# FFN gate/up and down stages: a seventh Strassen-style pair, weight sums added by DMA, previous block's down products interleaved with gate/up, and SBUF slots redistributed

A Trainium2 kernel in Tile, reviewed for correctness before it was run.

## The reference

~~~python
import jax, jax.numpy as jnp
from jax import lax
import numpy as np
D_MODEL = 2048
BATCH = 1
SEQ = 256
DEPTH = 1
GLA_HEADS = 4
GLA_DK = D_MODEL // 16
GLA_DV = D_MODEL // 8
GLA_GATE_RANK = 16
GLA_GATE_TAU = 16.0
GLA_CHUNK = 64
CONV_WIDTH = 4
NSA_HEADS = 8
NSA_KV_HEADS = 2
NSA_GROUP = NSA_HEADS // NSA_KV_HEADS
NSA_HEAD_DIM = 128
CMP_BLOCK = 32
CMP_STRIDE = 16
CMP_HIDDEN = 128
SEL_BLOCK = 64
SEL_TOPK = 16
WINDOW = 512
Q_BLOCK = 128
D_FF = -(-8 * D_MODEL // (3 * 256)) * 256
EPS = 1e-6
NEG = -1e30
GLA_QK = GLA_HEADS * GLA_DK
GLA_VW = GLA_HEADS * GLA_DV
GLA_QKV = 2 * GLA_QK + GLA_VW
NSA_QW = NSA_HEADS * NSA_HEAD_DIM
NSA_KVW = NSA_KV_HEADS * NSA_HEAD_DIM
MIX_WIDTH = GLA_VW + NSA_QW
PROJ_SIZES = (GLA_QKV, GLA_GATE_RANK, GLA_VW, NSA_QW, NSA_KVW, NSA_KVW, NSA_KVW, NSA_KVW, NSA_KVW, NSA_KVW, 3 * NSA_HEADS)
PROJ_WIDTH = sum(PROJ_SIZES)
kernel_name = 'hybrid_gla_nsa_block'
def rms_norm(u, g):
    uf = u.astype(jnp.float32)
    y = uf * lax.rsqrt(jnp.mean(uf * uf, axis=-1, keepdims=True) + EPS)
    return (y * g.astype(jnp.float32)).astype(u.dtype)
def causal_short_conv(u, w):
    s = u.shape[1]
    up = jnp.pad(u, ((0, 0), (CONV_WIDTH - 1, 0), (0, 0)))
    return sum(up[:, i:i + s] * w[i] for i in range(CONV_WIDTH))
def gla_mixer(q, k, v, gate_lr, out_gate, gate_w2, gate_b, norm_g):
    b_, s, _ = q.shape
    h, c = GLA_HEADS, GLA_CHUNK
    n_chunks = s // c
    log_a = jax.nn.log_sigmoid((gate_lr @ gate_w2 + gate_b).astype(jnp.float32)) / GLA_GATE_TAU
    def chunks(u, d):
        return u.reshape(b_, n_chunks, c, h, d).transpose(1, 0, 3, 2, 4)
    qc = chunks(q.astype(jnp.float32) * GLA_DK ** -0.5, GLA_DK)
    kc = chunks(k.astype(jnp.float32), GLA_DK)
    vc = chunks(v.astype(jnp.float32), GLA_DV)
    gc = chunks(log_a, GLA_DK)
    causal = jnp.tril(jnp.ones((c, c), dtype=bool))[:, :, None]
    def step(state, inp):
        qi, ki, vi, gi = inp
        b = jnp.cumsum(gi, axis=2)
        o_inter = jnp.einsum('bhtd,bhde->bhte', qi * jnp.exp(b), state)
        decay = jnp.exp(jnp.where(causal, b[:, :, :, None, :] - b[:, :, None, :, :], -jnp.inf))
        scores = jnp.einsum('bhtd,bhsd,bhtsd->bhts', qi, ki, decay)
        o_intra = jnp.einsum('bhts,bhse->bhte', scores, vi)
        b_last = b[:, :, -1:, :]
        state = (jnp.exp(b_last[:, :, 0, :])[..., None] * state
                 + jnp.einsum('bhsd,bhse->bhde', ki * jnp.exp(b_last - b), vi))
        return state, o_inter + o_intra
    state0 = jnp.zeros((b_, h, GLA_DK, GLA_DV), jnp.float32)
    _, o = lax.scan(step, state0, (qc, kc, vc, gc))
    o = o.transpose(1, 0, 3, 2, 4).reshape(b_, s, h, GLA_DV)
    o = rms_norm(o, norm_g) * jax.nn.silu(out_gate.astype(jnp.float32)).reshape(b_, s, h, GLA_DV)
    return o.reshape(b_, s, GLA_VW).astype(q.dtype)
def nsa_mixer(q, kc_raw, vc_raw, ks_raw, vs_raw, kw_raw, vw_raw, gate_logits,
              q_g, kc_g, ks_g, kw_g, k_pos, k_w1, k_w2, v_pos, v_w1, v_w2):
    b_, s, _ = q.shape
    hk, g, dh = NSA_KV_HEADS, NSA_GROUP, NSA_HEAD_DIM
    n_cmp = (s - CMP_BLOCK) // CMP_STRIDE + 1
    n_sel_blocks = s // SEL_BLOCK
    n_sel = min(SEL_TOPK, n_sel_blocks)
    scale = dh ** -0.5
    def heads(u, n):
        return u.reshape(b_, s, n, dh).transpose(0, 2, 1, 3)
    qh = rms_norm(heads(q, NSA_HEADS), q_g).reshape(b_, hk, g, s, dh)
    cmp_idx = jnp.arange(n_cmp)[:, None] * CMP_STRIDE + jnp.arange(CMP_BLOCK)[None, :]
    def compress(u, pos, w1, w2):
        blocks = u[:, :, cmp_idx] + pos
        flat = blocks.reshape(b_, hk, n_cmp, CMP_BLOCK * dh)
        return jax.nn.silu(flat @ w1) @ w2
    k_cmp = rms_norm(compress(heads(kc_raw, hk), k_pos, k_w1, k_w2), kc_g)
    v_cmp = compress(heads(vc_raw, hk), v_pos, v_w1, v_w2)
    cmp_end = jnp.arange(n_cmp) * CMP_STRIDE + CMP_BLOCK - 1
    c_start = jnp.arange(n_cmp)[:, None] * CMP_STRIDE
    s_start = jnp.arange(n_sel_blocks)[None, :] * SEL_BLOCK
    overlap = jnp.clip(jnp.minimum(c_start + CMP_BLOCK, s_start + SEL_BLOCK)
                       - jnp.maximum(c_start, s_start), 0, None).astype(jnp.float32) / CMP_STRIDE
    k_sel = rms_norm(heads(ks_raw, hk), ks_g).reshape(b_, hk, n_sel_blocks, SEL_BLOCK, dh)
    v_sel = heads(vs_raw, hk).reshape(b_, hk, n_sel_blocks, SEL_BLOCK, dh)
    win_pad = ((0, 0), (0, 0), (WINDOW, 0), (0, 0))
    k_win = jnp.pad(rms_norm(heads(kw_raw, hk), kw_g), win_pad)
    v_win = jnp.pad(heads(vw_raw, hk), win_pad)
    gates = jax.nn.sigmoid(gate_logits.astype(jnp.float32)).reshape(b_, s, hk, g, 3).transpose(0, 2, 3, 1, 4)
    gather_blocks = jax.vmap(jax.vmap(lambda blk, ix: blk[ix]))
    sel_offsets = jnp.arange(SEL_BLOCK)
    win_offsets = jnp.arange(WINDOW + Q_BLOCK)
    sel_ids = jnp.arange(n_sel_blocks)
    def query_block(s0):
        t = s0 + jnp.arange(Q_BLOCK)
        qb = lax.dynamic_slice_in_dim(qh, s0, Q_BLOCK, axis=3)
        sc = jnp.einsum('bhgqd,bhnd->bhgqn', qb, k_cmp).astype(jnp.float32) * scale
        mc = cmp_end[None, :] <= t[:, None]
        pc = jax.nn.softmax(jnp.where(mc, sc, NEG), axis=-1) * mc
        o_cmp = jnp.einsum('bhgqn,bhnd->bhgqd', pc.astype(v_cmp.dtype), v_cmp)
        imp = jnp.einsum('bhgqn,nj->bhqj', pc, overlap)
        jt = (t // SEL_BLOCK)[:, None]
        forced = (sel_ids == 0) | (sel_ids == jt) | (sel_ids == jt - 1)
        imp = jnp.where(sel_ids > jt, -jnp.inf, jnp.where(forced, jnp.inf, imp))
        _, idx = lax.top_k(imp, n_sel)
        ks = gather_blocks(k_sel, idx).reshape(b_, hk, Q_BLOCK, n_sel * SEL_BLOCK, dh)
        vs = gather_blocks(v_sel, idx).reshape(b_, hk, Q_BLOCK, n_sel * SEL_BLOCK, dh)
        kpos = (idx[..., None] * SEL_BLOCK + sel_offsets).reshape(b_, hk, Q_BLOCK, n_sel * SEL_BLOCK)
        ms = (kpos <= t[:, None])[:, :, None]
        ss = jnp.einsum('bhgqd,bhqkd->bhgqk', qb, ks).astype(jnp.float32) * scale
        ps = jax.nn.softmax(jnp.where(ms, ss, NEG), axis=-1)
        o_sel = jnp.einsum('bhgqk,bhqkd->bhgqd', ps.astype(vs.dtype), vs)
        kwb = lax.dynamic_slice_in_dim(k_win, s0, WINDOW + Q_BLOCK, axis=2)
        vwb = lax.dynamic_slice_in_dim(v_win, s0, WINDOW + Q_BLOCK, axis=2)
        wpos = s0 - WINDOW + win_offsets
        dist = t[:, None] - wpos[None, :]
        mw = (wpos[None, :] >= 0) & (dist >= 0) & (dist < WINDOW)
        sw = jnp.einsum('bhgqd,bhkd->bhgqk', qb, kwb).astype(jnp.float32) * scale
        pw = jax.nn.softmax(jnp.where(mw, sw, NEG), axis=-1)
        o_win = jnp.einsum('bhgqk,bhkd->bhgqd', pw.astype(vwb.dtype), vwb)
        gb = lax.dynamic_slice_in_dim(gates, s0, Q_BLOCK, axis=3)
        return gb[..., 0:1] * o_cmp + gb[..., 1:2] * o_sel + gb[..., 2:3] * o_win
    n_blocks = s // Q_BLOCK
    out = lax.map(query_block, jnp.arange(n_blocks) * Q_BLOCK)
    out = out.transpose(1, 0, 4, 2, 3, 5).reshape(b_, s, NSA_QW)
    return out.astype(q.dtype)
def hybrid_layer(x, attn_norm_g, w_in, gla_conv_w, gla_gate_w2, gla_gate_b, gla_norm_g,
                 nsa_q_norm_g, nsa_kc_norm_g, nsa_ks_norm_g, nsa_kw_norm_g,
                 cmp_k_pos, cmp_k_w1, cmp_k_w2, cmp_v_pos, cmp_v_w1, cmp_v_w2,
                 w_out, ffn_norm_g, w_gate, w_up, w_down):
    n = rms_norm(x, attn_norm_g)
    proj = n @ w_in
    offsets = np.cumsum(PROJ_SIZES)[:-1].tolist()
    (g_qkv, g_lr, g_out, nq, kc, vc, ks, vs, kw, vw, ng) = jnp.split(proj, offsets, axis=-1)
    g_qkv = jax.nn.silu(causal_short_conv(g_qkv, gla_conv_w))
    gq, gk, gv = jnp.split(g_qkv, [GLA_QK, 2 * GLA_QK], axis=-1)
    gla_out = gla_mixer(gq, gk, gv, g_lr, g_out, gla_gate_w2, gla_gate_b, gla_norm_g)
    nsa_out = nsa_mixer(nq, kc, vc, ks, vs, kw, vw, ng,
                        nsa_q_norm_g, nsa_kc_norm_g, nsa_ks_norm_g, nsa_kw_norm_g,
                        cmp_k_pos, cmp_k_w1, cmp_k_w2, cmp_v_pos, cmp_v_w1, cmp_v_w2)
    h = x + jnp.concatenate([gla_out, nsa_out], axis=-1) @ w_out
    m = rms_norm(h, ffn_norm_g)
    return h + (jax.nn.silu(m @ w_gate) * (m @ w_up)) @ w_down
def setup_inputs(seed: int = 0) -> dict:
    key = jax.random.key(seed)
    ks = jax.random.split(key, 22)
    def dense(k, shape, fan_in):
        return jax.random.normal(k, shape, jnp.float32) * fan_in ** -0.5
    def gain(k, d):
        return 1.0 + 0.02 * jax.random.normal(k, (DEPTH, d), jnp.float32)
    dh = NSA_HEAD_DIM
    return {
        'x': jax.random.normal(ks[0], (BATCH, SEQ, D_MODEL), jnp.float32),
        'attn_norm_g': gain(ks[1], D_MODEL),
        'w_in': dense(ks[2], (DEPTH, D_MODEL, PROJ_WIDTH), D_MODEL),
        'gla_conv_w': dense(ks[3], (DEPTH, CONV_WIDTH, GLA_QKV), CONV_WIDTH),
        'gla_gate_w2': dense(ks[4], (DEPTH, GLA_GATE_RANK, GLA_QK), GLA_GATE_RANK),
        'gla_gate_b': 0.02 * jax.random.normal(ks[5], (DEPTH, GLA_QK), jnp.float32),
        'gla_norm_g': gain(ks[6], GLA_DV),
        'nsa_q_norm_g': gain(ks[7], dh),
        'nsa_kc_norm_g': gain(ks[8], dh),
        'nsa_ks_norm_g': gain(ks[9], dh),
        'nsa_kw_norm_g': gain(ks[10], dh),
        'cmp_k_pos': 0.1 * jax.random.normal(ks[11], (DEPTH, CMP_BLOCK, dh), jnp.float32),
        'cmp_k_w1': dense(ks[12], (DEPTH, CMP_BLOCK * dh, CMP_HIDDEN), CMP_BLOCK * dh),
        'cmp_k_w2': dense(ks[13], (DEPTH, CMP_HIDDEN, dh), CMP_HIDDEN),
        'cmp_v_pos': 0.1 * jax.random.normal(ks[14], (DEPTH, CMP_BLOCK, dh), jnp.float32),
        'cmp_v_w1': dense(ks[15], (DEPTH, CMP_BLOCK * dh, CMP_HIDDEN), CMP_BLOCK * dh),
        'cmp_v_w2': dense(ks[16], (DEPTH, CMP_HIDDEN, dh), CMP_HIDDEN),
        'w_out': dense(ks[17], (DEPTH, MIX_WIDTH, D_MODEL), MIX_WIDTH),
        'ffn_norm_g': gain(ks[18], D_MODEL),
        'w_gate': dense(ks[19], (DEPTH, D_MODEL, D_FF), D_MODEL),
        'w_up': dense(ks[20], (DEPTH, D_MODEL, D_FF), D_MODEL),
        'w_down': dense(ks[21], (DEPTH, D_FF, D_MODEL), D_FF),
    }
def reference(x, attn_norm_g, w_in, gla_conv_w, gla_gate_w2, gla_gate_b, gla_norm_g,
              nsa_q_norm_g, nsa_kc_norm_g, nsa_ks_norm_g, nsa_kw_norm_g,
              cmp_k_pos, cmp_k_w1, cmp_k_w2, cmp_v_pos, cmp_v_w1, cmp_v_w2,
              w_out, ffn_norm_g, w_gate, w_up, w_down):
    for l in range(DEPTH):
        x = hybrid_layer(x, attn_norm_g[l], w_in[l], gla_conv_w[l], gla_gate_w2[l], gla_gate_b[l],
                         gla_norm_g[l], nsa_q_norm_g[l], nsa_kc_norm_g[l], nsa_ks_norm_g[l],
                         nsa_kw_norm_g[l], cmp_k_pos[l], cmp_k_w1[l], cmp_k_w2[l], cmp_v_pos[l],
                         cmp_v_w1[l], cmp_v_w2[l], w_out[l], ffn_norm_g[l], w_gate[l], w_up[l],
                         w_down[l])
    return x
_drawn_inputs = setup_inputs
def setup_inputs(seed=0):
    import zlib
    import numpy as np
    out = dict(_drawn_inputs(seed))
    spreads = {}
    factors = {'attn_norm_g': 4.508,
     'gla_gate_w2': 4.034,
     'gla_gate_b': 187.674,
     'gla_norm_g': 6.426,
     'nsa_q_norm_g': 8.0,
     'nsa_kc_norm_g': 200.0,
     'nsa_ks_norm_g': 8.0,
     'nsa_kw_norm_g': 8.0,
     'cmp_k_pos': 8.0,
     'ffn_norm_g': 13.061,
     'cmp_v_pos': 8.0}
    for name, (base, spread) in spreads.items():
        noise = np.random.default_rng([zlib.crc32(name.encode()), seed]).standard_normal(out[name].shape)
        drawn = base * np.exp(spread * noise) if base else spread * noise
        out[name] = __import__('jax').numpy.asarray(drawn.astype(out[name].dtype))
    for name, factor in factors.items():
        out[name] = (out[name] * factor).astype(out[name].dtype)
    return out
~~~

## The kernel before

This version passed the check below.

Parts that the change does not touch are left out, as marked.

~~~python
from contextlib import ExitStack, nullcontext
import concourse.bass as bass
import concourse.tile as tile
from concourse import mybir
from concourse._compat import with_exitstack
from concourse.masks import make_identity
F32 = mybir.dt.float32
F32R = mybir.dt.float32r
BF16 = mybir.dt.bfloat16
AF = mybir.ActivationFunctionType
ALU = mybir.AluOpType
AX = mybir.AxisListType
P = 128
S = 256
NT = S // P
D = 2048
KT = D // P
DFF = 5632
FB = 512
NFB = DFF // FB
EPS = 1e-6
NEG = -1e30
ISQ = 128.0 ** -0.5
NCMP = 15
TAU = 16.0
WARM = (3, 1)
LINE = 256
LEVELS = (0, 1, 2, 4, 8, 16, 32, 64)
NLEV = len(LEVELS)
C_LR, C_GO, C_NQ, C_KC, C_KS, C_KW, C_NG = 2048, 2064, 3088, 4112, 4624, 5136, 5648
@with_exitstack
def kernel_body(
    ctx: ExitStack, tc: tile.TileContext, x, attn_norm_g, w_in, conv_w, gate_w2, gate_b, gla_norm_g,
    q_g, kc_g, ks_g, kw_g, k_pos, k_w1, k_w2, v_pos, v_w1, v_w2, w_out, ffn_norm_g, w_gate, w_up, w_down,
    out,
):
    nc = tc.nc
    act, mm = nc.scalar.activation, nc.tensor.matmul
    TT, TS, STT = nc.vector.tensor_tensor, nc.vector.tensor_scalar, nc.vector.scalar_tensor_tensor
    kp = ctx.enter_context(tc.tile_pool(name="kp", bufs=1))
    gp = ctx.enter_context(tc.tile_pool(name="gp", bufs=1))
    pp = ctx.enter_context(tc.tile_pool(name="pp", bufs=8, space=bass.MemoryType.PSUM))
    cp = tc.alloc_tile_pool(name="cp", bufs=1)
    s1p = tc.alloc_tile_pool(name="s1p", bufs=1)
    s2p = tc.alloc_tile_pool(name="s2p", bufs=1)
    wp = tc.alloc_tile_pool(name="wp", bufs=2)
    n_tiles = [0]
    def slot(pool, tag, bufs, align=None):
        def f(shape, dt=F32):
            n_tiles[0] += 1
            return pool.tile([P] + list(shape), dt, tag=tag, bufs=bufs, name=f"{tag}_{n_tiles[0]}", align_bytes=align)
        return f
    g4, g2, g1, small = slot(gp, "g4", 23, LINE), slot(s2p, "g2", 13), slot(s1p, "g1", 7), slot(s1p, "sm", 12)
    def bank():
        n_tiles[0] += 1
        return pp.tile([P, 512], F32, tag="bank", name=f"bank_{n_tiles[0]}")
    def behind(op):
        return tc.issue_after(op.ins) if op is not None else nullcontext()
    def f32(t):
        return t.bitcast(F32)
    urgent, later = [], []
    def side():
        for queue in (urgent, later):
            while queue:
                try:
                    next(queue[0])
                    return
                except StopIteration:
                    queue.pop(0)
    def drain(queue):
        while queue:
            for _ in queue.pop(0):
                pass
    def drive(mains, pace):
        credit = 0.0
        for m in mains:
            for units in m:
                credit += units
                while credit >= pace:
                    side()
                    credit -= pace
    last = {}
    def weight(tag, nk, w, bufs, dt=F32R):
        n_tiles[0] += 1
        if tag == "raw":
            t = wp.tile([P, 4 * 536], dt, tag=tag, bufs=bufs, name=f"{tag}_{n_tiles[0]}")
            return t[:, :nk * w].rearrange("p (k w) -> p k w", w=w)
        line = LINE // 4
        t = wp.tile([P, 2, 9 * line], dt, tag=tag, bufs=bufs, name=f"{tag}_{n_tiles[0]}", align_bytes=LINE)
        return t[:, :nk, :w]
    def load(src, nk, w):
        r = weight("raw", nk, w, 3, F32)
        last["dma"] = nc.sync.dma_start(r, src)
        return r
    def split(r, nk, w, k0=0, fine=False):
        res = []
        for k in range(k0, nk, 2):
            h, o = weight("hi", 2, w, 4), weight("lo", 2, w, 4)
            for i, n in ((0, 1), (1, 1)) if fine else ((0, 2),):
                act(h[:, i:i + n], r[:, k + i:k + i + n], AF.Copy)
                TT(o[:, i:i + n], r[:, k + i:k + i + n], f32(h[:, i:i + n]), ALU.subtract)
            res += [(h[:, 0], o[:, 0]), (h[:, 1], o[:, 1])]
        return res
    def fetch(mat, k0, nk, c0, w):
        return load(mat[k0 * P:(k0 + nk) * P, c0:c0 + w].rearrange("(k p) w -> p k w", p=P), nk, w)
    xv = x.rearrange("(t p) d -> p t d", p=P)
    NQ = 4
    def load_x(q):
        xt = g4([NT, 512])
        nc.sync.dma_start(xt, xv[:, :, q * 512:(q + 1) * 512])
        return xt
    def small_loads():
        nc.sync.dma_start(rows[0:16, :], ffn_norm_g.rearrange("o (c p) -> (o c) p", p=P))
        for i, a in enumerate((q_g, kc_g, ks_g, kw_g)):
            nc.sync.dma_start(rows[16 + i:17 + i, :], a)
        nc.sync.dma_start(rows2[0:64, :], conv_w.rearrange("o i (c p) -> (o i c) p", p=P))
        nc.sync.dma_start(rows2[64:96, :], k_pos[0])
        nc.sync.dma_start(rows2[96:128, :], v_pos[0])
        nc.sync.dma_start(w2b[0:16, :], gate_w2[0])
        nc.sync.dma_start(w2b[16:17, :], gate_b)
        nc.sync.dma_start(gng, gla_norm_g.to_broadcast([P, 256]))
        nc.sync.dma_start(cw2[:, 0, :], k_w2[0])
        nc.sync.dma_start(cw2[:, 1, :], v_w2[0])
    wi = w_in[0]
    W0 = 528
    rows0, rows, rows2 = g1([P]), g1([P]), g1([P])
    w2b = cp.tile([P, 512], F32, name="w2b")
    gng = cp.tile([P, 256], F32, name="gng")
    cw2 = cp.tile([P, 2, P], F32, name="cw2")
    x_sb, first = [g4([NT, 512])], [weight("raw", 4, W0, 3, F32) for _ in range(2)]
    def first_rows(queue, k0, k1):
        queue.dma_start(first[k0 // 4][:, k0 % 4:k0 % 4 + k1 - k0],
                        wi[k0 * P:k1 * P, C_LR:C_LR + W0].rearrange("(k p) w -> p k w", p=P))
    def first_x(queue, c):
        queue.dma_start(x_sb[0][:, :, c * 256:(c + 1) * 256], xv[:, :, c * 256:(c + 1) * 256])
    first_x(nc.sync, 0)
    nc.scalar.dma_start(rows0[0:16, :], attn_norm_g.rearrange("o (c p) -> (o c) p", p=P))
    first_rows(nc.scalar, 0, 1)
    first_rows(nc.sync, 1, 2)
    first_rows(nc.scalar, 2, 3)
    first_x(nc.sync, 1)
    first_rows(nc.scalar, 3, 4)
    x_sb.append(load_x(1))
    first_rows(nc.scalar, 4, 6)
    first_rows(nc.sync, 6, 8)
    x_sb += [load_x(2), load_x(3)]
    warm = g1([2, P])
    nc.vector.memset(warm, 0.0)
    act(g1([P]), warm[:, 0, :], AF.Silu)
    wb = bank()
    def warm_up(n):
# ... lines 152 to 154 left out
    ident = kp.tile([P, P], F32, name="ident")
    make_identity(nc, ident)
    mhalf = kp.tile([P, 16], F32, name="mhalf")
# ... lines 158 to 162 left out
    cols = kp.tile([P, 164], F32, name="cols")
# ... lines 164 to 169 left out
    kgain = cp.tile([P, 3], F32, name="kgain")
# ... lines 171 to 207 left out
    def rms(out, ss):
# ... lines 209 to 211 left out
        rsqrt_(out, ms)
    def chunk(banks, xh, xl, ws, first_, end, parts=((0, 512),), t_first=False, onto=False, by_part=False):
        order = [(k, i, t) for k in range(4) for t in range(NT) for i in range(3)]
        if t_first:
# ... lines 216 to 227 left out
    n_h, n_l = [], []
    def proj(c0, evac, parts=((0, 512),), start=None):
        w = parts[-1][0] + parts[-1][1]
        banks = [[bank()[:, :pw] for _ in range(NT)] for _, pw in parts]
        ws = start(0) if start else None
        for q in range(NQ):
            if not start:
                ws = split(fetch(wi, 4 * q, 4, c0, w), 4, w)
            for i, u in enumerate(chunk(banks, n_h[q], n_l[q], ws, q == 0, q == 3, parts, by_part=start is not None)):
                yield u
                if start and q == 0 and i == 7:
                    with behind(last["mm"]):
                        start(0, ws)
                if start and i == (6 if q else 16) and q < 3:
                    with behind(last["mm"] if q == 0 else None):
                        nxt = start(q + 1)
            if start and q < 3:
                ws = nxt
        evac(banks)
    ssx = cp.tile([P, NT, NQ], F32, name="ssx")
    rx = cp.tile([P, NT], F32, name="rx")
    rx2 = cp.tile([P, NT], F32, name="rx2")
    turn_rest = []
    def first_chunk(q, res=None):
        if res is None:
            hi, lo = g4([4, S], F32R), g4([4, S], F32R)
            n_h.append(hi)
            n_l.append(lo)
            r = first[q] if q < 2 else fetch(wi, 4 * q, 4, C_LR, W0)
            turn = flip(x_sb[q], q, ag, hi, lo)
            for _ in range(2):
                next(turn)
            if q == 0:
                with behind(last["t"]):
                    warm_up(WARM[1])
                turn_rest.append((turn, r))
                next(turn)
                with behind(have_cols), behind(last["a"]):
                    return split(r, 2, W0, fine=True)
            next(turn)
            with behind(last["a"]):
                res = split(r, 2, W0)
        else:
            turn, r = turn_rest.pop()
        for _ in turn:
            pass
        with behind(last["a"]):
            res += split(r, 4, W0, 2, fine=q == 0)
            squares(x_sb[q], q, ssx)
        if q == 3:
            rms(rx, ssx)
            TT(rx2, rx, rx, ALU.mult)
            urgent.append(cols_rest())
        return res
    lrT = cp.tile([P, S], F32, name="lrT")
    nc.gpsimd.memset(lrT, 1.0)
    gout = [g4([NT, 512]) for _ in range(2)]
    def ev_go(b):
        def f(banks):
            if b == 0:
                lr = small([NT, 16])
                for t in range(NT):
                    TS(lr[:, t, :], banks[0][t][:, 0:16], rx[:, t:t + 1], None, ALU.mult)
            for t in range(NT):
                at = 0
                for bk in banks:
                    src = bk[t][:, 16:] if b == 0 and at == 0 else bk[t]
                    n = src.shape[1]
                    act(gout[b][:, t, at:at + n], src, AF.Silu, scale=rx[:, t:t + 1])
                    at += n
            if b == 0:
                later.append(gla_gate(lr))
        return f
    lmask = cp.tile([P, NLEV, P], F32, name="lmask")
    cneg = cp.tile([P, 2, P], BF16, name="cneg")
    identb = cp.tile([P, P], BF16, name="identb")
    mneg = cp.tile([P, NT, NCMP], F32, name="mneg")
    mone = cp.tile([P, NT, NCMP], F32, name="mone")
    def affine(ap, pattern, base, cm, fill=0.0):
        nc.gpsimd.affine_select(
            out=ap, in_=ap, pattern=pattern, compare_op=ALU.is_ge, fill=fill, base=base, channel_multiplier=cm)
    def constants():
        nc.gpsimd.memset(lmask, 1.0)
        for li, l in enumerate(LEVELS):
            if l == 0:
                affine(lmask[:, li, :], [[-1, P]], 0, 1)
                affine(lmask[:, li, :], [[1, P]], 0, -1)
                continue
            nb = P // (2 * l)
            v = lmask[:, li, :].rearrange("p (b h i) -> p b h i", h=2, i=l)
            nc.gpsimd.memset(v[:, :, 0, :], 0.0)
            affine(v[:, :, 1, :], [[-2 * l, nb], [0, l]], 0, 1)
            affine(v[:, :, 1, :], [[2 * l, nb], [0, l]], l - 1, -1)
        cnegf = g1([2, P])
        nc.gpsimd.memset(cnegf, 0.0)
        affine(cnegf, [[0, 2], [-1, P]], 0, 1, NEG)
        nc.vector.tensor_copy(cneg, cnegf)
        nc.vector.tensor_copy(identb, ident)
        nc.gpsimd.memset(mneg, 0.0)
        affine(mneg, [[P, NT], [-16, NCMP]], -31, 1, NEG)
        nc.gpsimd.memset(mone, 1.0)
        affine(mone, [[P, NT], [-16, NCMP]], -31, 1, 0.0)
    dec = {}
    def gla_gate(lr):
        dec["f"], dec["r"] = g4([4, S]), g4([4, S])
        nc.gpsimd.memset(dec["r"], 0.0)
        for _ in range(20):
            yield
        p = bank()
        for t in range(NT):
            transpose(p[:16, t * P:(t + 1) * P], lr[:, t, :])
        nc.vector.tensor_copy(lrT[:16, :], p[:16, :S])
        for _ in range(24):
            yield
        z, pz = dec["f"], []
        for i in range(2):
            pz.append(bank())
            for h in range(2):
                c = (2 * i + h) * P
                mm(pz[i][:, h * S:(h + 1) * S], w2b[:, c:c + P], lrT, start=True, stop=True)
                yield
        for i in range(2):
            act(z[:, 2 * i:2 * i + 2, :], pz[i], AF.Abs)
        yield
        act(z, z, AF.Exp, scale=-1.0)
        for _ in range(4):
# ... lines 354 to 358 left out
        yield
    qT, kT = g4([4, S]), g4([4, S])
    v_sb = [g4([1024]) for _ in range(NT)]
    def turn_pair(src, pair):
        p = bank()
        for j in range(2):
            for t in range(NT):
                c = (2 * pair + j) * P
                transpose(p[:, j * S + t * P:j * S + (t + 1) * P], src[:, t, c:c + P])
            yield
        return p.rearrange("p (j s) -> p j s", j=2)
    def scaled(banks):
        u = g4([NT, 512])
        for t in range(NT):
            act(u[:, t, :], banks[0][t], AF.Copy, scale=rx[:, t:t + 1])
        return u
    def conv(u, ct, dst):
        for _ in range(8):
            yield
        for pair in range(2):
            ps = yield from turn_pair(u, pair)
            y = g2([2, S])
            for c in range(2):
                ch = ct + 2 * pair + c
                TS(y[:, c, :], ps[:, c, :], cw[:, 3, ch:ch + 1], None, ALU.mult)
                for i in range(1, 4):
                    STT(y[:, c, i:], ps[:, c, :S - i], cw[:, 3 - i, ch:ch + 1], y[:, c, i:], ALU.mult, ALU.add)
            yield from dst(pair, y)
    def ev_conv(ct, dst):
        def f(banks):
            urgent.append(conv(scaled(banks), ct, dst))
        return f
    def to_qk(dst):
        def f(pair, y):
            act(dst[:, 2 * pair:2 * pair + 2, :], y, AF.Silu)
            yield
        return f
    def to_v(b):
        def f(pair, y):
            act(y, y, AF.Silu)
            c0 = (4 * b + 2 * pair) * P
            for _ in range(10):
                yield
            p = bank()
            for t in range(NT):
                for c in range(2):
                    transpose(p[:, t * S + c * P:t * S + (c + 1) * P], y[:, c, t * P:(t + 1) * P])
                yield
            for t in range(NT):
                nc.scalar.copy(v_sb[t][:, c0:c0 + 2 * P], p[:, t * S:(t + 1) * S])
        return f
    m_h, m_l = {}, {}
    def gla_decay(hp):
        e = dec[hp] = {}
        hs = slice(2 * hp, 2 * hp + 2)
        def cut(a, l):
            return a.rearrange("p h (n r i) -> p (h n) r i", r=2, i=l)
        f_, r_, q_, k_ = (a[:, hs, :] for a in (dec["f"], dec["r"], qT, kT))
        for l in LEVELS[1:]:
            e[l] = g2([2, S])
            f, r, q, k, ev = (cut(a, l) for a in (f_, r_, q_, k_, e[l]))
            n = f.shape[1]
# ... lines 421 to 424 left out
            yield
            TT(r[:, :, 0, :], r[:, :, 0, :], f[:, :, 1, l - 1:l].to_broadcast([P, n, l]), ALU.add)
            TT(f[:, :, 1, :], f[:, :, 1, :], f[:, :, 0, l - 1:l].to_broadcast([P, n, l]), ALU.add)
            if l > 1:
                TT(ev[:, :, 0, :], ev[:, :, 0, :], k[:, :, 0, :], ALU.mult)
# ... lines 430 to 491 left out
    def gla_turn(h, y):
# ... lines 493 to 501 left out
        put_mix(h // 2, slice(2 * (h % 2), 2 * (h % 2) + 2), slice(0, S), p.rearrange("p (j s) -> p j s", j=2))
    def in_parts(hi, lo, ps):
        act(hi, ps, AF.Copy)
        TT(lo, ps, f32(hi), ALU.subtract)
# ... lines 506 to 536 left out
    def ev_kv(br):
        def f(banks):
# ... lines 539 to 541 left out
            if br == 1:
                gate = st["gate"] = cp.tile([P, NT, 24], F32, name="gate")
# ... lines 544 to 582 left out
    kcm = cp.tile([P, 2 * NCMP], F32, name="kcm")
    vcm = [cp.tile([P, 2, P], F32R, name=f"vcm{i}") for i in range(2)]
# ... lines 585 to 640 left out
    def ev_nq(kv):
        def f(banks):
# ... lines 643 to 649 left out
            s_ = sc[kv] = cp.tile([P, NT, 4], F32, name=f"sc{kv}")
# ... lines 651 to 668 left out
    def nsa_scores(kv, t, res):
# ... lines 670 to 675 left out
        pr = [pr[j // 2][:, j % 2] if t else pr[0][:, j] for j in range(4)]
        mxs, nb, sums = small([4, 2]), small([4, 2]), small([4, 2])
        pc_ = bank()
        for j in range(4):
            p = bank()
            sv = p[:, :2 * ns].rearrange("p (b s) -> p b s", b=2)
            for i, (a, b) in enumerate(((qh, kh), (qh, kl), (ql, kh))):
                mm(sv, a[:, j], b, start=(i == 0), stop=False, skip_group_check=True)
                yield
            mm(sv[:, :, t * P:], identb, cneg, start=False, stop=True, skip_group_check=True)
            mm(pc_[:, j * NCMP:(j + 1) * NCMP], qf[:, j], kcm[:, kv * NCMP:(kv + 1) * NCMP],
               start=True, stop=True)
            yield
            nc.vector.tensor_reduce(mxs[:, j, :], sv, AX.X, ALU.max)
            TS(nb[:, j, :], mxs[:, j, :], scv[:, j:j + 1], -1.0, ALU.mult, ALU.mult)
            for b in range(2):
                act(pr[j][:, b, :], sv[:, b, :], AF.Exp, bias=nb[:, j, b:b + 1], scale=scv[:, j:j + 1],
                    accum_out=sums[:, j, b:b + 1])
        cpad = g2([4, P])
        nc.gpsimd.memset(cpad, 0.0)
        c = cpad[:, :, :NCMP]
        TT(c, pc_[:, :4 * NCMP].rearrange("p (h n) -> p h n", h=4), scv.unsqueeze(2).to_broadcast([P, 4, NCMP]), ALU.mult)
        TT(c, c, mneg[:, t, :].unsqueeze(1).to_broadcast([P, 4, NCMP]), ALU.add)
        mx = small([4])
        nc.vector.tensor_reduce(mx, c, AX.X, ALU.max)
        TT(c, c, mx.unsqueeze(2).to_broadcast([P, 4, NCMP]), ALU.subtract)
        act(c, c, AF.Exp)
        sm = small([4])
        nc.vector.tensor_reduce(sm, c, AX.X, ALU.add)
        nc.vector.reciprocal(sm, sm)
        TT(sm, sm, gv[:, 0, :], ALU.mult)
        TT(c, c, mone[:, t, :].unsqueeze(1).to_broadcast([P, 4, NCMP]), ALU.mult)
        TT(c, c, sm.unsqueeze(2).to_broadcast([P, 4, NCMP]), ALU.mult)
        rs = small([4, 2])
        nc.vector.reciprocal(rs, sums)
        TT(rs, rs, gv[:, 1:3, :].rearrange("p b h -> p h b"), ALU.mult)
        for j in range(4):
            for b in range(2):
                TS(pr[j][:, b, :], pr[j][:, b, :], rs[:, j, b:b + 1], None, ALU.mult)
        res.update(pr=pr, c=cpad)
    def nsa_out(kv, t, res):
        pr, c, tb = res["pr"], res["c"], slice(t * P, (t + 1) * P)
        if t == 0:
            m_h[2 + kv], m_l[2 + kv] = g4([4, S], F32R), g4([4, S], F32R)
        todo = [None] + [(b, s_) for b in range(2) for s_ in range(t + 1)]
        pts = []
        def turn(i):
            pt = bank()
            for j in range(4):
                src = pr[j][:, todo[i][0], todo[i][1] * P:(todo[i][1] + 1) * P] if i else c[:, j, :]
                transpose(pt[:, j * P:(j + 1) * P], src)
                if j % 2:
                    yield
            pts.append((g2([512], F32R), g2([512], F32R)))
            in_parts(*pts[i], pt)
        po = bank()
        yield from turn(0)
        for i, at in enumerate(todo):
            if i + 1 < len(todo):
                yield from turn(i + 1)
            vh, vl = (st[v][:, at[0], at[1], kv * P:(kv + 1) * P] for v in ("vh", "vl")) if i else (v[:, kv, :] for v in vcm)
            for j, (v, p) in enumerate(((vh, pts[i][0]), (vh, pts[i][1]), (vl, pts[i][0]))):
                mm(po, v, p, start=(i == 0 and j == 0), stop=(i == len(todo) - 1 and j == 2))
                yield
        put_mix(2 + kv, slice(0, 4), tb, po.rearrange("p (j s) -> p j s", j=4))
    def nsa_mix():
        tiles = [(kv, t) for kv in range(2) for t in range(NT)]
        res = {u: {} for u in tiles}
        def ready(u):
            while u[0] not in nq:
                yield
        for i, u in enumerate(tiles):
            yield from ready(u)
            yield from nsa_scores(*u, res[u])
            if i:
                yield from nsa_out(*tiles[i - 1], res[tiles[i - 1]])
        for _ in range(2):
            yield
        yield from nsa_out(*tiles[-1], res[tiles[-1]])
    h_sb = []
    hT_h, hT_l = [], []
    ssh = kp.tile([P, NT, NQ], F32, name="ssh")
    hscale, hback = kp.tile([P, NT], F32, name="hscale"), kp.tile([P, NT], F32, name="hback")
    def w_out_half(half):
        for n in range(4):
            banks = [bank() for _ in range(NT)]
            for c in range(2):
                i = 2 * half + c
                ws = split(fetch(w_out[0], 4 * i, 4, n * 512, 512), 4, 512)
                yield from chunk([banks], m_h[i], m_l[i], ws, c == 0, c == 1)
            for t in range(NT):
                TT(h_sb[n][:, t, :], banks[t], h_sb[n][:, t, :], ALU.add)
            if half:
                hi, lo = g4([4, S], F32R), g4([4, S], F32R)
                hT_h.append(hi)
                hT_l.append(lo)
                urgent.append(turn_h(n, hi, lo))
    SEVENS = [(0, 2, 4), (0, 2, 4, 5)] + [(0, 1, 2, 3, 4, 5) for f in range(2, NFB)]
    EARLY = (0, 2, 4, 5)
    LATE = {0: (1, 3)}
    OLD = (1, 3)
    ORDERS = [OLD + (0, 5, 2, 4, 6, 7), (0, 1, 2, 3, 4, 6, 5, 7)] + [(0, 1, 2, 6, 3, 4, 5, 7)] * 9
    forms = {}
    turned = set()
    def pair_forms(pair, v):
        f = g2([4, P])
        forms[pair] = None
        a0, a1, b0, b1 = v[:, 0, :P], v[:, 0, P:], v[:, 1, :P], v[:, 1, P:]
        TT(f[:, 0], b1, a1, ALU.subtract)
        TT(f[:, 1], f[:, 0], b0, ALU.subtract)
        TT(f[:, 2], b0, b1, ALU.subtract)
        TT(f[:, 3], a0, f[:, 1], ALU.add)
        r = forms[pair] = g4([2, 4, P], F32R)
        in_parts(r[:, 0], r[:, 1], f)
    def turn_h(n, hi, lo):
        for _ in range(4 if n < 3 else 0):
            yield
        squares(h_sb[n], n, ssh)
        if n == 0:
            TS(hback, ssh[:, :, 0], 1.0 / 512, EPS, ALU.mult, ALU.add)
            rsqrt_(hscale, hback)
            TT(hback, hback, hscale, ALU.mult)
        hs = g4([NT, 512])
        for t in range(NT):
            act(hs[:, t, :], h_sb[n][:, t, :], AF.Copy, scale=hscale[:, t:t + 1])
        for _ in range(0 if n else 2):
            yield
        for pair in range(2):
            p = bank()
            for j in range(2):
                k = 2 * pair + j
                for t in range(NT):
                    transpose(p[:, j * S + t * P:j * S + (t + 1) * P], hs[:, t, k * P:(k + 1) * P])
                yield
            v = g2([2, S])
            for j in range(2):
                k = 2 * pair + j
                g = fg[:, 4 * n + k:4 * n + k + 1]
                act(v[:, j, :], p[:, j * S:(j + 1) * S], AF.Copy, scale=g)
            ks = slice(2 * pair, 2 * pair + 2)
            in_parts(hi[:, ks, :], lo[:, ks, :], v)
            turned.update((4 * n + 2 * pair, 4 * n + 2 * pair + 1))
            if 2 * n + pair in EARLY:
                pair_forms(2 * n + pair, v)
    def late_forms(pair):
        k = 2 * pair % 4
        v = g2([2, S])
        TT(v, *(f32(x[pair // 2][:, k:k + 2, :]) for x in (hT_h, hT_l)), ALU.add)
        pair_forms(pair, v)
    rf = kp.tile([P, NT], F32, name="rf")
    fw = {}
    def ffn_pools():
        nonlocal g2, small
        for pool in (wp, s2p, s1p, cp):
            pool.release()
        fr = ctx.enter_context(tc.tile_pool(name="fr", bufs=1, reuse_waits="tile"))
        fs = ctx.enter_context(tc.tile_pool(name="fs", bufs=1, reuse_waits="tile"))
        fp = ctx.enter_context(tc.tile_pool(name="fp", bufs=1, reuse_waits="tile"))
        fw["raw"], fw["two"] = slot(fr, "fraw", 3, LINE), slot(fp, "ftwo", 4, LINE)
        g2, small = slot(fs, "f2", 6), slot(fs, "fm", 4)
        fw["sum"] = slot(fs, "fsum", 3, LINE)
    def load4(parts):
        r, at = fw["raw"]([4, 512]) if fw else weight("raw", 4, 512, 3, F32), 0
        for mat, k0, nk, c0 in parts:
            nc.sync.dma_start(r[:, at:at + nk], mat[k0 * P:(k0 + nk) * P, c0:c0 + 512].rearrange("(k p) w -> p k w", p=P))
            at += nk
        return r
    def two_parts():
        w = fw["two"]([2, 4, 512], F32R)
        return w[:, 0], w[:, 1]
    def parts_of(src):
        if not fw:
            return split(src, 4, 512)
        n = src.shape[1]
        hi, lo = two_parts()
        in_parts(hi[:, :n], lo[:, :n], src)
        return [(hi[:, k], lo[:, k]) for k in range(n)]
    def gate_up(fb, aTs, before):
        banks = {}
        def product(q, a, w, k):
            if q not in banks:
                banks[q] = bank()
                new = True
            else:
                new = False
            for i, (x, m) in enumerate(((a[0], w[k][0]), (a[0], w[k][1]), (a[1], w[k][0]))):
                todo[q] -= 1
                mm(banks[q], x, m, start=new and i == 0, stop=todo[q] == 0)
        def tokens(k, t):
            assert k in turned
            return tuple(x[k // 4][:, k % 4, t * P:(t + 1) * P] for x in (hT_h, hT_l))
        order, sevens = ORDERS[fb], SEVENS[fb]
        last7 = max(sevens, key=order.index)
        todo = dict.fromkeys((1, 5, 6, 7), 3 * len(sevens))
        todo.update(dict.fromkeys((2, 3, 4), 3 * len(sevens) + 6 * (8 - len(sevens))))
        todo[8] = 6 * (8 - len(sevens))
        for at, pair in enumerate(order):
            if fb == 0 and at == len(OLD):
                ffn_pools()
            a, b = 2 * pair, 2 * pair + 1
            r = load4([(w_gate[0], a, 2, fb * FB), (w_up[0], a, 2, fb * FB)])
            if pair in sevens:
                w = parts_of(r[:, 0:3])
                s1, s2 = fw["sum"]([2, 512]), fw["sum"]([2, 512])
                TT(s1, r[:, 1:3], r[:, 3:4].to_broadcast([P, 2, 512]), ALU.add)
                TT(s2[:, 0], s1[:, 1], r[:, 1], ALU.add)
                TT(s2[:, 1], s2[:, 0], r[:, 0], ALU.add)
                f = [tuple(forms[pair][:, i, j] for i in range(2)) for j in range(4)]
                product(1, tokens(b, 0), w, 1)
                yield 2
                product(2, tokens(a, 0), w, 0)
                yield 2
                product(3, f[3], w, 2)
                yield 2
                hi_, lo_ = two_parts()
                in_parts(hi_[:, 0:2], lo_[:, 0:2], s1)
                in_parts(hi_[:, 2:4], lo_[:, 2:4], s2)
                w = [(hi_[:, k], lo_[:, k]) for k in range(4)]
                for q, x, k in ((5, f[0], 0), (7, f[2], 1), (6, f[1], 2), (4, tokens(a, 1), 3)):
                    product(q, x, w, k)
                    yield 2
            else:
                w = parts_of(r)
                for q, t, m in ((2, 0, 0), (3, 0, 1), (4, 1, 0), (8, 1, 1)):
                    for j in range(2):
                        product(q, tokens(a + j, t), w, 2 * m + j)
                        yield 2
            if pair == last7:
                q1, q7u, q5u, q57u = (g2([512]) for _ in range(4))
                act(q1, banks[1], AF.Copy)
                TT(q7u, banks[6], q1, ALU.add)
                TT(q5u, banks[5], q7u, ALU.subtract)
                TT(q7u, banks[7], q7u, ALU.add)
                TT(q57u, banks[5], q7u, ALU.subtract)
                if before is not None:
                    urgent.append(before)
        if fb == 0:
            drain(urgent)
            rms(rf, ssh)
            TT(rf, rf, hback, ALU.mult)
        gs = []
        for t, (g, gq, u_, uq) in enumerate(((q1, 2, q5u, 3), (q7u, 4, q57u, 8))):
            TT(g, banks[gq], g, ALU.add)
            act(g, g, AF.Silu, scale=rf[:, t:t + 1])
            TT(u_, banks[uq], u_, ALU.add)
            STT(g, u_, rf[:, t:t + 1], g, ALU.mult, ALU.mult)
            gs.append(g)
        turns[fb] = turn_act(gs, aTs)
    turns = {}
    def turn_act(gs, aTs):
        hi, lo = g4([4, S], F32R), g4([4, S], F32R)
        aTs.append((hi, lo))
        for t in range(NT):
            ts = slice(t * P, (t + 1) * P)
            p = bank()
            for j in range(4):
                mm(p[:, j * P:(j + 1) * P], gs[t][:, j * P:(j + 1) * P], ident, is_transpose=True,
                   start=(j == 0), stop=(j == 3), skip_group_check=True)
                if j % 2:
                    yield
            pv = p.rearrange("p (j s) -> p j s", j=4)
            in_parts(hi[:, :, ts], lo[:, :, ts], pv)
    def down(f0, aTs, last):
        todo = list(LATE.get(f0, ()))
        for m in range(2):
            banks = [[bank() for _ in range(NT)] for _ in range(2)]
            for i in range(2):
                for t in range(NT):
                    nc.scalar.copy(banks[i][t], h_sb[2 * m + i][:, t, :])
            for f, (ah, al) in enumerate(aTs):
                end = f == len(aTs) - 1
                for i, n in enumerate((2 * m, 2 * m + 1)):
                    ws = parts_of(load4([(w_down[0], 4 * (f0 + f), 4, n * 512)]))
                    yield from chunk([banks[i]], ah, al, ws, False, end, t_first=last and end, onto=True)
                    if todo:
                        late_forms(todo.pop(0))
                    if not end:
                        continue
                    for t in range(NT):
                        if not last:
                            nc.scalar.copy(h_sb[n][:, t, :], banks[i][t])
                            continue
                        for c in range(0, 512, 256):
                            cs = slice(c, c + 256)
                            (nc.vector.tensor_copy if c else nc.scalar.copy)(h_sb[n][:, t, cs], banks[i][t][:, cs])
                            nc.sync.dma_start(out[t * P:(t + 1) * P, n * 512 + c:n * 512 + c + 256], h_sb[n][:, t, cs])
    drive([proj(C_LR, ev_go(0), ((0, 256), (256, 272)), first_chunk)], 2)
    constants()
    drive([proj(C_GO + 512, ev_go(1)), proj(0, ev_conv(0, to_qk(qT))), proj(512, ev_conv(4, to_qk(kT))),
           proj(1024, ev_conv(8, to_v(0))), proj(1536, ev_conv(12, to_v(1)))], 1.5)
    later.append(gla_mix())
    drive([proj(C_KC, ev_kc), proj(C_KS, ev_kv(0)),
           proj(C_KW, ev_kv(1), ((0, 256), (256, 280))), proj(C_NQ, ev_nq(0))], 2.5)
    later.append(nsa_mix())
    drive([proj(C_NQ + 512, ev_nq(1))], 2.5)
    h_sb += [load_x(q) for q in range(NQ)]
    drive([w_out_half(0)], 2)
    drain(urgent)
    drain(later)
    drive([w_out_half(1)], 6)
    acts = []
    for f in range(NFB):
        drive([gate_up(f, acts, turns.get(f - 1))], 2 if f == 0 else 3)
        if f == NFB - 1:
            urgent.append(turns[f])
        if f:
            drive([down(f - 1, acts[f - 1:f], False)], 3)
    drive([down(NFB - 1, acts[NFB - 1:], True)], 3)
_INS = ['x', 'attn_norm_g', 'w_in', 'gla_conv_w', 'gla_gate_w2', 'gla_gate_b', 'gla_norm_g', 'nsa_q_norm_g',
        'nsa_kc_norm_g', 'nsa_ks_norm_g', 'nsa_kw_norm_g', 'cmp_k_pos', 'cmp_k_w1', 'cmp_k_w2', 'cmp_v_pos',
        'cmp_v_w1', 'cmp_v_w2', 'w_out', 'ffn_norm_g', 'w_gate', 'w_up', 'w_down']
def kernel(**inputs):
    import numpy as _np
    import concourse.bacc as _bacc
    import concourse.tile as _tile
    from concourse import mybir as _mybir
    from concourse.bass_utils import run_bass_kernel_spmd as _run
    nc = _bacc.Bacc("TRN2", target_bir_lowering=False, num_devices=1)
    arrays, args = {}, []
    for name in _INS:
        a = _np.ascontiguousarray(inputs[name])
        if name == 'x':
            a = a.reshape(S, D)
        arrays[f"in_{name}_dram"] = a
        args.append(nc.dram_tensor(f"in_{name}_dram", a.shape, _mybir.dt.from_np(a.dtype), kind="ExternalInput").ap())
    args.append(nc.dram_tensor("out_0_dram", (S, D), _mybir.dt.float32, kind="ExternalOutput").ap())
    with _tile.TileContext(nc) as tc:
        kernel_body(tc, *args)
    r = _run(nc, [arrays], core_ids=[0])
    return r.results[0]["out_0_dram"].reshape(1, S, D)
~~~

## The change

From feed-forward block 2 onward, seven of the eight contraction pairs use the seven-product form, and for every other pair GpSimd's accumulating DMA forms the first weight sums instead of VectorE. Seven products occupy seven PSUM banks, so the eighth bank carries the previous block's activation transposes and its down projection, placed at fixed product counts inside gate/up and kept in order on TensorE. The SBUF for this comes from moving the GLA decay pair out of `g4` into a phase-one pool and retuning the FFN tags, with the total unchanged.

~~~diff
--- before.py
+++ after.py
@@ -49,9 +49,10 @@
         def f(shape, dt=F32):
             n_tiles[0] += 1
             return pool.tile([P] + list(shape), dt, tag=tag, bufs=bufs, name=f"{tag}_{n_tiles[0]}", align_bytes=align)
         return f
-    g4, g2, g1, small = slot(gp, "g4", 23, LINE), slot(s2p, "g2", 13), slot(s1p, "g1", 7), slot(s1p, "sm", 12)
+    g4, g2, g1, small = slot(gp, "g4", 21, LINE), slot(s2p, "g2", 13), slot(s1p, "g1", 7), slot(s1p, "sm", 12)
+    g4m = slot(s2p, "g4m", 2, LINE)
     def bank():
         n_tiles[0] += 1
         return pp.tile([P, 512], F32, tag="bank", name=f"bank_{n_tiles[0]}")
     def behind(op):
@@ -328,9 +329,9 @@
         nc.gpsimd.memset(mone, 1.0)
         affine(mone, [[P, NT], [-16, NCMP]], -31, 1, 0.0)
     dec = {}
     def gla_gate(lr):
-        dec["f"], dec["r"] = g4([4, S]), g4([4, S])
+        dec["f"], dec["r"] = g4m([4, S]), g4m([4, S])
         nc.gpsimd.memset(dec["r"], 0.0)
         for _ in range(20):
             yield
         p = bank()
@@ -769,13 +770,14 @@
                 hi, lo = g4([4, S], F32R), g4([4, S], F32R)
                 hT_h.append(hi)
                 hT_l.append(lo)
                 urgent.append(turn_h(n, hi, lo))
-    SEVENS = [(0, 2, 4), (0, 2, 4, 5)] + [(0, 1, 2, 3, 4, 5) for f in range(2, NFB)]
+    SEVENS = [(0, 2, 4), (0, 2, 4, 5)] + [(0, 1, 2, 3, 4, 5, 6)] * 9
+    ADDED = [(), ()] + [(0, 2, 4, 6)] * 9
     EARLY = (0, 2, 4, 5)
-    LATE = {0: (1, 3)}
+    LATE = {0: (1, 3, 6)}
     OLD = (1, 3)
-    ORDERS = [OLD + (0, 5, 2, 4, 6, 7), (0, 1, 2, 3, 4, 6, 5, 7)] + [(0, 1, 2, 6, 3, 4, 5, 7)] * 9
+    ORDERS = [OLD + (0, 5, 2, 4, 6, 7), (0, 1, 2, 3, 4, 6, 5, 7)] + [(0, 1, 2, 3, 4, 5, 6, 7)] * 9
     forms = {}
     turned = set()
     def pair_forms(pair, v):
         f = g2([4, P])
@@ -830,17 +832,26 @@
             pool.release()
         fr = ctx.enter_context(tc.tile_pool(name="fr", bufs=1, reuse_waits="tile"))
         fs = ctx.enter_context(tc.tile_pool(name="fs", bufs=1, reuse_waits="tile"))
         fp = ctx.enter_context(tc.tile_pool(name="fp", bufs=1, reuse_waits="tile"))
-        fw["raw"], fw["two"] = slot(fr, "fraw", 3, LINE), slot(fp, "ftwo", 4, LINE)
-        g2, small = slot(fs, "f2", 6), slot(fs, "fm", 4)
-        fw["sum"] = slot(fs, "fsum", 3, LINE)
+        fw["raw"], fw["two"] = slot(fr, "fraw", 4, LINE), slot(fp, "ftwo", 4, LINE)
+        g2, small = slot(fs, "f2", 4), slot(fs, "fm", 4)
+        fw["sum"], fw["added"] = slot(fs, "fsum", 2, LINE), slot(fs, "fadd", 2, LINE)
     def load4(parts):
         r, at = fw["raw"]([4, 512]) if fw else weight("raw", 4, 512, 3, F32), 0
         for mat, k0, nk, c0 in parts:
-            nc.sync.dma_start(r[:, at:at + nk], mat[k0 * P:(k0 + nk) * P, c0:c0 + 512].rearrange("(k p) w -> p k w", p=P))
+            nc.sync.dma_start(r[:, at:at + nk], rows_of(mat, k0, nk, c0))
             at += nk
         return r
+    def rows_of(mat, k0, nk, c0):
+        return mat[k0 * P:(k0 + nk) * P, c0:c0 + 512].rearrange("(k p) w -> p k w", p=P)
+    def added_sums(a, c0):
+        s = fw["added"]([2, 512])
+        gb, ua, ub = (rows_of(m[0], k, 1, c0) for m, k in ((w_gate, a + 1), (w_up, a), (w_up, a + 1)))
+        nc.gpsimd.dma_start(s[:, 0:1], gb)
+        nc.gpsimd.dma_start(s[:, 1:2], ua)
+        nc.gpsimd.dma_start(s, ub.to_broadcast([P, 2, 512]), accum_op=ALU.add)
+        return s
     def two_parts():
         w = fw["two"]([2, 4, 512], F32R)
         return w[:, 0], w[:, 1]
     def parts_of(src):
@@ -849,9 +860,12 @@
         n = src.shape[1]
         hi, lo = two_parts()
         in_parts(hi[:, :n], lo[:, :n], src)
         return [(hi[:, k], lo[:, k]) for k in range(n)]
-    def gate_up(fb, aTs, before):
+    def in_turn(strict, *args, **kw):
+        with behind(last.get("pe") if strict else None):
+            last["pe"] = mm(*args, **kw)
+    def gate_up(fb, aTs, before, between=None):
         banks = {}
         def product(q, a, w, k):
             if q not in banks:
                 banks[q] = bank()
@@ -859,57 +873,61 @@
             else:
                 new = False
             for i, (x, m) in enumerate(((a[0], w[k][0]), (a[0], w[k][1]), (a[1], w[k][0]))):
                 todo[q] -= 1
-                mm(banks[q], x, m, start=new and i == 0, stop=todo[q] == 0)
+                in_turn(between is not None, banks[q], x, m, start=new and i == 0, stop=todo[q] == 0)
         def tokens(k, t):
             assert k in turned
             return tuple(x[k // 4][:, k % 4, t * P:(t + 1) * P] for x in (hT_h, hT_l))
         order, sevens = ORDERS[fb], SEVENS[fb]
         last7 = max(sevens, key=order.index)
+        free_bank = all(pair in sevens for pair in order[:order.index(last7)])
         todo = dict.fromkeys((1, 5, 6, 7), 3 * len(sevens))
         todo.update(dict.fromkeys((2, 3, 4), 3 * len(sevens) + 6 * (8 - len(sevens))))
         todo[8] = 6 * (8 - len(sevens))
         for at, pair in enumerate(order):
             if fb == 0 and at == len(OLD):
                 ffn_pools()
             a, b = 2 * pair, 2 * pair + 1
-            r = load4([(w_gate[0], a, 2, fb * FB), (w_up[0], a, 2, fb * FB)])
             if pair in sevens:
+                added = pair in ADDED[fb]
+                if added:
+                    s1 = added_sums(a, fb * FB)
+                r = load4([(w_gate[0], a, 2, fb * FB), (w_up[0], a, 1 if added else 2, fb * FB)])
                 w = parts_of(r[:, 0:3])
-                s1, s2 = fw["sum"]([2, 512]), fw["sum"]([2, 512])
-                TT(s1, r[:, 1:3], r[:, 3:4].to_broadcast([P, 2, 512]), ALU.add)
+                if not added:
+                    s1 = fw["sum" if ADDED[fb] else "added"]([2, 512])
+                    TT(s1, r[:, 1:3], r[:, 3:4].to_broadcast([P, 2, 512]), ALU.add)
+                s2 = fw["sum"]([2, 512])
                 TT(s2[:, 0], s1[:, 1], r[:, 1], ALU.add)
                 TT(s2[:, 1], s2[:, 0], r[:, 0], ALU.add)
                 f = [tuple(forms[pair][:, i, j] for i in range(2)) for j in range(4)]
-                product(1, tokens(b, 0), w, 1)
-                yield 2
-                product(2, tokens(a, 0), w, 0)
-                yield 2
-                product(3, f[3], w, 2)
-                yield 2
-                hi_, lo_ = two_parts()
-                in_parts(hi_[:, 0:2], lo_[:, 0:2], s1)
-                in_parts(hi_[:, 2:4], lo_[:, 2:4], s2)
-                w = [(hi_[:, k], lo_[:, k]) for k in range(4)]
-                for q, x, k in ((5, f[0], 0), (7, f[2], 1), (6, f[1], 2), (4, tokens(a, 1), 3)):
+                for j, (q, x, k) in enumerate(((1, tokens(b, 0), 1), (2, tokens(a, 0), 0), (3, f[3], 2),
+                                               (5, f[0], 0), (7, f[2], 1), (6, f[1], 2), (4, tokens(a, 1), 3))):
+                    if j == 3:
+                        hi_, lo_ = two_parts()
+                        in_parts(hi_[:, 0:2], lo_[:, 0:2], s1)
+                        in_parts(hi_[:, 2:4], lo_[:, 2:4], s2)
+                        w = [(hi_[:, k], lo_[:, k]) for k in range(4)]
                     product(q, x, w, k)
                     yield 2
+                    if between is not None:
+                        yield from between.get(7 * at + j + 1, ())
             else:
-                w = parts_of(r)
+                w = parts_of(load4([(w_gate[0], a, 2, fb * FB), (w_up[0], a, 2, fb * FB)]))
                 for q, t, m in ((2, 0, 0), (3, 0, 1), (4, 1, 0), (8, 1, 1)):
                     for j in range(2):
                         product(q, tokens(a + j, t), w, 2 * m + j)
                         yield 2
+            if between is None and before is not None and (at == 0 if free_bank else pair == last7):
+                urgent.append(before)
             if pair == last7:
                 q1, q7u, q5u, q57u = (g2([512]) for _ in range(4))
                 act(q1, banks[1], AF.Copy)
                 TT(q7u, banks[6], q1, ALU.add)
                 TT(q5u, banks[5], q7u, ALU.subtract)
                 TT(q7u, banks[7], q7u, ALU.add)
                 TT(q57u, banks[5], q7u, ALU.subtract)
-                if before is not None:
-                    urgent.append(before)
         if fb == 0:
             drain(urgent)
             rms(rf, ssh)
             TT(rf, rf, hback, ALU.mult)
@@ -919,26 +937,46 @@
             act(g, g, AF.Silu, scale=rf[:, t:t + 1])
             TT(u_, banks[uq], u_, ALU.add)
             STT(g, u_, rf[:, t:t + 1], g, ALU.mult, ALU.mult)
             gs.append(g)
-        turns[fb] = turn_act(gs, aTs)
+        turns[fb] = turn_act(gs, aTs, 1 if fb in WITHIN else 6 if fb else 0)
     turns = {}
-    def turn_act(gs, aTs):
+    WITHIN = range(1, NFB - 1)
+    TURNS, HALVES, OVER = (11, 15), (23, 27, 31, 35, 39, 43, 46, 49), ()
+    def down_parts(f0, aTs, upto):
+        parts = {}
+        def half(n, t):
+            if t == 0:
+                parts[n] = parts_of(load4([(w_down[0], 4 * f0, 4, n * 512)]))
+            ws = parts[n]
+            ah, al = aTs[f0]
+            b = bank()
+            nc.scalar.copy(b, h_sb[n][:, t, :])
+            for k in range(4):
+                for i, (x, m) in enumerate(((ah, ws[k][0]), (ah, ws[k][1]), (al, ws[k][0]))):
+                    in_turn(True, b, x[:, k, t * P:(t + 1) * P], m, start=False, stop=(k == 3 and i == 2),
+                            skip_group_check=True)
+                yield 2
+            nc.scalar.copy(h_sb[n][:, t, :], b)
+        return [half(n, t) for n in range(upto) for t in range(NT)]
+    def turn_act(gs, aTs, gap):
         hi, lo = g4([4, S], F32R), g4([4, S], F32R)
         aTs.append((hi, lo))
         for t in range(NT):
             ts = slice(t * P, (t + 1) * P)
             p = bank()
             for j in range(4):
-                mm(p[:, j * P:(j + 1) * P], gs[t][:, j * P:(j + 1) * P], ident, is_transpose=True,
-                   start=(j == 0), stop=(j == 3), skip_group_check=True)
+                in_turn(gap == 1, p[:, j * P:(j + 1) * P], gs[t][:, j * P:(j + 1) * P], ident, is_transpose=True,
+                        start=(j == 0), stop=(j == 3), skip_group_check=True)
                 if j % 2:
-                    yield
+                    yield 0
             pv = p.rearrange("p (j s) -> p j s", j=4)
             in_parts(hi[:, :, ts], lo[:, :, ts], pv)
-    def down(f0, aTs, last):
+            for _ in range(gap if t == 0 else 0):
+                yield 0
+    def down(f0, aTs, last, ms=(0, 1)):
         todo = list(LATE.get(f0, ()))
-        for m in range(2):
+        for m in ms:
             banks = [[bank() for _ in range(NT)] for _ in range(2)]
             for i in range(2):
                 for t in range(NT):
                     nc.scalar.copy(banks[i][t], h_sb[2 * m + i][:, t, :])
@@ -973,13 +1011,26 @@
     drain(urgent)
     drain(later)
     drive([w_out_half(1)], 6)
     acts = []
+    def some(gen, n):
+        for _ in range(n):
+            yield next(gen)
+    left = []
+    def later_parts(f):
+        end = f == NFB - 2
+        turn, halves = turns[f], left + down_parts(f, acts, 2 if end else 4)
+        at = (OVER if left else ()) + HALVES
+        left[:] = halves[len(at):]
+        return {TURNS[0]: some(turn, 3), TURNS[1]: turn, **dict(zip(at, halves))}
     for f in range(NFB):
-        drive([gate_up(f, acts, turns.get(f - 1))], 2 if f == 0 else 3)
+        inner = f - 1 in WITHIN
+        drive([gate_up(f, acts, turns.get(f - 1), later_parts(f - 1) if inner else None)], 2 if f == 0 else 3)
+        drain(urgent)
         if f == NFB - 1:
             urgent.append(turns[f])
-        if f:
+            drive([down(f - 1, acts[f - 1:f], False, (1,))], 3)
+        elif f and not inner:
             drive([down(f - 1, acts[f - 1:f], False)], 3)
     drive([down(NFB - 1, acts[NFB - 1:], True)], 3)
 _INS = ['x', 'attn_norm_g', 'w_in', 'gla_conv_w', 'gla_gate_w2', 'gla_gate_b', 'gla_norm_g', 'nsa_q_norm_g',
         'nsa_kc_norm_g', 'nsa_ks_norm_g', 'nsa_kw_norm_g', 'cmp_k_pos', 'cmp_k_w1', 'cmp_k_w2', 'cmp_v_pos',
~~~

## The check

The check is the build for the chip, then a run in the instruction-level simulator with its race detector on. The run must end, and the outputs must be finite and agree with the reference within bounds. The ways it can end:

A. it passes
B. a data race: two accesses to the same memory (SBUF, PSUM or DRAM) that nothing orders, a PSUM bank conflict among them
C. a semaphore race: a wait that different increments can meet, or an increment or clear that is not ordered with a wait and can change what the wait sees
D. deadlock or hang: instructions wait on each other for ever, whether the build finds the cycle, the simulator stops, or the run times out
E. NaN or inf turns up in an output or on the way
F. wrong values: finite, but they differ from the reference by more than the check allows
G. a read of memory that was never written or still holds another tile's data, or an access out of bounds
H. the build refuses the kernel: no space, an operand or instruction that the hardware rules do not allow, or a check of the builder such as low-precision accumulation
I. the chip stops the program with an error

## The review, before the run

**SBUF space.** The FFN tags took 23·4 + 3·8 + 6·2 + 3·4 + 4·16 = 204 KiB. Now they take 21·4 + 4·8 + 4·2 + 2·4 + 2·4 + 4·16 = 204 KiB. Phase one moves 8 KiB from `gp` to `s2p`, plus at most one alignment pad.

**`g4`, 21 slots.**
- Steady state is `h_sb` 4, `hT` 8, forms 7 and one activation pair 2, which is exactly 21.
- Block f's pair is first written at product 11 of `gate_up(f+1)`. Block f-1's pair was last read in the half at product 49 of `gate_up(f)`, so two pairs never coexist there.
- In `down(0)`, 4+8+7+2 is again 21.
- After `gate_up(10)`, `hT` and the forms are dead, so two live pairs fit.
- After GLA, phase one has two fewer slots than before. With part of that code omitted, an estimate around `nsa_scores(0,1)` is mix 4, k/v 4, q 6, `pr` 3 and `h_sb` 4, which is 21. That is tight. A brief overshoot should clear because other ready work can release slots.

**`f2`, cut from 6 to 4.** This place deserves the least trust.
- In block 1, `free_bank` is false, so `turn_act(0)` is queued only at `pair == last7`.
- Block 0's two `gs` tiles are therefore live when block 1 asks for `q1, q7u, q5u, q57u`. That is six tiles in code order for four slots.
- `q1` and `q7u` get slots, and `TT(q5u, ...)` waits.
- The waiting write needs the transposes of `gs[0]`. They need only a bank, and `act(q1, banks[1], ...)` and `TT(q7u, banks[6], q1)` have already freed two.
- These transposes are not strict (`gap == 1` is false for block 0) and do not depend on `q5u`. They can run first, so there is no cycle.
- In later blocks the turn ends near product 15 and `last7` comes at 49, so the peak is four.
- `late_forms` in `down(0)` needs `gs` 2 + `v` + `f` = 4.

**PSUM, 8 banks.** Banks 1 to 7 are live from pair 0. Turns and halves use one bank at a time, and bank 8 opens only in pair 7, after key 49. Keys reach 7·6+7 = 49, so none is lost.

**Written bits.** `half` copies `h_sb` into a bank and accumulates with `start=False`. By the Trainium skill's PSUM page, this adds only where the bits are set. Products write all 512 columns. `turn_act` starts only at `j == 0` and then covers all four quarters. Halves never clear bits. Every possible predecessor leaves a full bank of set bits.

**Strict TensorE order.** `in_turn` adds edges in code order only. From block 2, live counts fit in that order: `ftwo` at most 3 of 4, `fsum` 2 of 2, `fadd` at most 2, `fraw` below 4.

**Accumulating DMA.** The issuing engine is GpSimd, which the skill's DMA page requires for accumulation. Each destination element is named once; only the source repeats. Tile sees the write-after-write on `s` and waits for both loads. The values are gb+ub and ua+ub, as in the old `TT(s1, ...)`. `r[:, 3]` is neither loaded nor read for added pairs.

**Down coverage.** Blocks 1 to 8 get eight halves each. Block 9 gets n = 0, 1 inside `gate_up(10)` and n = 2, 3 from `down(..., (1,))`. Blocks 0 and 10 use the full `down`. No term is missing or doubled.

**Generators.** `some(turn, 3)` matches two transpose yields and one gap yield. Yields inside the mains are now numbers, as `credit += units` needs. `turn_act(10)` needs 11 side steps. Any remainder should run during the `t_first` token-0 products, before token 1 is read.

**Forms and counts.** Pairs 1, 3 and 6 come from `LATE` in `down(0)`, before `gate_up(2)`. `todo` is 21, 27 and 6, which matches the products.

**Numerics.** One more pair takes the seven-product form in the same split precision, so the error should barely move.

A 0.75, B 0.04, C 0.01, D 0.10, E 0.01, F 0.03, G 0.02, H 0.03, I 0.01
Forecast: A.

## The result

The version passed the check. It also gave the right result on a Trainium2 chip.

## Which parts matter

Each of these was run through the same check:

- the change without its part at lines 923 to 981 (from `turns[fb] = turn_act(gs, aTs)`) of the kernel before: passed the check

## Why

The full version passed the check and gave the right result on the chip. The change without its part at lines 923 to 981 also passed. That run keeps the seven-product pairs, the accumulating DMAs and the new slot counts, with the old separate `down` stage, so those parts hold without the interleaving. The interleaving holds on top of them.

**The eighth PSUM bank.** From block 2 on, pair 0 opens banks for products 1, 2, 3, 5, 7, 6 and 4, which is seven of eight. The turn enters at product 11 and asks for one bank per token half. The halves follow from product 23, one bank each, and `nc.scalar.copy(h_sb[n][:, t, :], b)` empties each bank before the next half needs it. Product 8 opens its bank only in pair 7, after the last half at 49. A half keyed at 50 or later would never run, because `between.get(7 * at + j + 1, ())` is reached only in seven-product pairs. A term of the down projection would then be missing (not run).

**Seeding by ScalarE.** `nc.scalar.copy(b, h_sb[n][:, t, :])` is followed by matmuls with `start=False`. The Trainium skill's PSUM page says that a ScalarE write leaves the written bits alone, and that such a matmul adds only where they are set. From block 1's products on, which again open all eight banks, each user of a bank leaves all 512 columns set. Products write the full width, and `turn_act` clears only at `j == 0` and then covers four quarters with fp32 transposes. A predecessor that cleared the bank and wrote only part of it would make the residual vanish in the other columns (not run).

**`f2` with four slots.** In block 1, `free_bank` is false. The four tiles of `q1, q7u, q5u, q57u = (g2([512]) for _ in range(4))` come in code order before the transposes that read block 0's two `gs` tiles. The first write of `q5u` therefore waits for a later reader. That reader needs only a bank, and `act(q1, banks[1], AF.Copy)` and `TT(q7u, banks[6], q1, ALU.add)` have already freed two. Block 0's turn has `gap` 0, so `in_turn(gap == 1, ...)` adds no order, and the scheduler may place it first. In later blocks the turn ends near product 15 and the four tiles come at 49.

**Strict order.** `last["pe"] = mm(*args, **kw)` chains each strict instruction to the instruction issued through `in_turn` before it in code order. Weights for one `n` span two halves, for example products 23 and 27. With the two operand sets of the running pair, that makes at most three of four `ftwo` tiles.

**Sums by DMA.** Two loads fill `s`, then `accum_op=ALU.add` adds `ub` to both halves. Tile tracks the writes to `s` and makes the third DMA wait. Each destination element is named once; only the source repeats. Added pairs load three of four slices and never read `r[:, 3:4]`. Running the old `TT(s1, ...)` for them would read unwritten or stale bytes (not run).

**Coverage.** Blocks 1 to 8 run eight halves each. Block 9 runs four, and `down(f - 1, acts[f - 1:f], False, (1,))` does the other two column groups. Blocks 0 and 10 use the full `down`.

**Not settled.** Only one part was left out in a run, so no slip named here was tried. How close `g4` comes to its 21 slots in the first phase cannot be counted exactly from the lines printed.

## On a chip

Here the chip run also gave the right result, as stated. In general a simulator pass leaves open what PSUM bits and data an earlier kernel left behind, which the skill's PSUM page says persist across executes; here full-width products with `start=new and i == 0` rewrite all eight banks in block 0, before any half relies on the bits.

## The review in hindsight

The forecast was right. The step that decided it was the `f2` count: it placed the waiting write of `q5u` and the later transposes in code order, saw six tiles for four slots, and closed the suspicion with the two banks freed by `act(q1, ...)` and `TT(q7u, ...)` and with the absence of strict order for block 0.

The bank count and the check that the largest key is 49 closed two other likely faults, a wait for a ninth bank and a lost half.

One step was softer than the rest: "A brief overshoot should clear because other ready work can release slots" is a hope rather than an order shown by a line. Some of the code needed to settle it is left out, and the step was marked as an estimate. "Any remainder should run during the `t_first` token-0 products" was likewise not counted out, since the units that `chunk` yields are not printed.

## What to carry to other kernels

When a change cuts a tag's slots, count the live tiles in code order at each place where a new one is asked for. If the count goes over, check that the work which frees a slot needs nothing from the waiter and carries no added order behind it. When ScalarE seeds a PSUM bank for accumulation, check that every possible last user before it left the written bits set over the full width, on every partition that will be accumulated. When work is inserted at numbered points, check that every number is actually reached.
